# A change to a kernel

A Trainium2 kernel in raw Bass. Each change is traced through the code before it is run; then its result is given, and at the end why.

## The inputs

From the reference program:

~~~python
D_MODEL = 1024
BATCH = 1
SEQ = 512
DEPTH = 2
DEC_BATCH = 1
DEC_SEQ = 256
PAST_LEN = 128
N_META = 16
BLOCK = 128
WINDOW = 128
N_HEADS = 8
N_KV_HEADS = 2
GQA_GROUP = N_HEADS // N_KV_HEADS
HEAD_DIM = 64
Q_DIM = N_HEADS * HEAD_DIM
KV_DIM = N_KV_HEADS * HEAD_DIM
POOL_DIM = D_MODEL // 2
POOL_WINDOWS = (2, 4, 8, 16)
N_POOL_GROUPS = len(POOL_WINDOWS)
POOL_GROUP = POOL_DIM // N_POOL_GROUPS
IN_DIM = Q_DIM + 2 * KV_DIM + POOL_DIM
MIX_DIM = Q_DIM + POOL_DIM
N_FOURIER_GROUPS = 4
FOURIER_GROUP = D_MODEL // N_FOURIER_GROUPS
D_FF = 2816
N_EVEN = (DEPTH + 1) // 2
N_ODD = DEPTH // 2
EPS = 1e-6
NEG_INF = -1e30
kernel_name = "hybrid_bidir_swa_pool_fnet_encoder"
_drawn_inputs = setup_inputs
def setup_inputs(seed: int = 0) -> dict:
    key = jax.random.key(seed)
    ks = jax.random.split(key, 20)
    f32 = jnp.float32
    def nrm(k, shape, scale):
        return jax.random.normal(k, shape, f32) * scale
    def gain(k, shape):
        return 1.0 + 0.02 * jax.random.normal(k, shape, f32)
    return {
        "x_prompt": nrm(ks[0], (BATCH, SEQ, D_MODEL), 1.0),
        "x_sample": nrm(ks[1], (DEC_BATCH, DEC_SEQ, D_MODEL), 1.0),
        "meta_tokens": nrm(ks[2], (N_META, D_MODEL), 1.0),
        "norm_ffn1": gain(ks[3], (DEPTH, D_MODEL)),
        "ffn1_w_gate": nrm(ks[4], (DEPTH, D_MODEL, D_FF), D_MODEL ** -0.5),
        "ffn1_w_up": nrm(ks[5], (DEPTH, D_MODEL, D_FF), D_MODEL ** -0.5),
        "ffn1_w_down": nrm(ks[6], (DEPTH, D_FF, D_MODEL), D_FF ** -0.5),
        "norm_mix": gain(ks[7], (DEPTH, D_MODEL)),
        "w_in_ap": nrm(ks[8], (N_EVEN, D_MODEL, IN_DIM), D_MODEL ** -0.5),
        "attn_sink": nrm(ks[9], (N_EVEN, N_HEADS), 0.5),
        "pool_w": nrm(ks[10], (N_EVEN, N_POOL_GROUPS, POOL_GROUP, POOL_GROUP), POOL_GROUP ** -0.5),
        "pool_scale": gain(ks[11], (N_EVEN, POOL_DIM)),
        "w_out_ap": nrm(ks[12], (N_EVEN, MIX_DIM, D_MODEL), MIX_DIM ** -0.5),
        "w_out_fourier": nrm(ks[13], (N_ODD, D_MODEL, D_MODEL), D_MODEL ** -0.5),
        "norm_ffn2": gain(ks[14], (DEPTH, D_MODEL)),
        "ffn2_w_gate": nrm(ks[15], (DEPTH, D_MODEL, D_FF), D_MODEL ** -0.5),
        "ffn2_w_up": nrm(ks[16], (DEPTH, D_MODEL, D_FF), D_MODEL ** -0.5),
        "ffn2_w_down": nrm(ks[17], (DEPTH, D_FF, D_MODEL), D_FF ** -0.5),
        "norm_final": gain(ks[18], (D_MODEL,)),
    }
def setup_inputs(seed=0):
    import zlib
    import numpy as np
    out = dict(_drawn_inputs(seed))
    spreads = {}
    factors = {'norm_ffn1': 5.222,
     'norm_mix': 3.657,
     'attn_sink': 60.352,
     'pool_scale': 5.024,
     'norm_ffn2': 6.078,
     'norm_final': 8.391}
    for name, (base, spread) in spreads.items():
        noise = np.random.default_rng([zlib.crc32(name.encode()), seed]).standard_normal(out[name].shape)
        drawn = base * np.exp(spread * noise) if base else spread * noise
        out[name] = __import__('jax').numpy.asarray(drawn.astype(out[name].dtype))
    for name, factor in factors.items():
        out[name] = (out[name] * factor).astype(out[name].dtype)
    return out
~~~

## The kernel

This version passes the check below. Parts that the changes do not touch are left out, as marked.

~~~python
from contextlib import ExitStack
from dataclasses import dataclass
import numpy as np
import concourse.bass as bass
from concourse import mybir
from concourse.alu_op_type import AluOpType as ALU
P = 128
D_MODEL, D_FF, N_META = 1024, 2816, 16
L_PROMPT, L_SAMPLE = 512 + N_META, 256 + N_META
SEQS = ((0, L_PROMPT), (L_PROMPT, L_SAMPLE))
T = L_PROMPT + L_SAMPLE
TH = T // 2
KD = D_MODEL // P
# ... lines 14 to 51 left out
FOLD = [L // 2 + 2 for _, L in SEQS]
# ... lines 53 to 56 left out
NORMS = ("ffn1_0", "mix_0", "ffn2_0", "ffn1_1", "mix_1", "ffn2_1", "final")
# ... lines 58 to 66 left out
FFN_COLS = [sum(n for _, n in bank_runs[0]) for bank_runs in FFN_TOKENS]
# ... lines 68 to 71 left out
CHUNK_OF = [c for c, n in enumerate(CHUNKS) for _ in range(n)]
# ... lines 73 to 79 left out
DOWN_ADDS = (("A", 0, 0), ("B", 1, 1), ("A", 0, 1), ("B", 0, 1), ("A", 1, 1), ("C", 0, 0), ("A", 1, 0))
# ... lines 81 to 119 left out
GU = [[0] * FF_TILES for _ in range(N_FFN)]
DS = [[[0] * GROUPS for _ in range(PLAIN_CHUNK)] for _ in range(N_FFN)]
# ... lines 122 to 137 left out
def plan_raw(what, cols, kind="raw"):
    load = plan_load(what, cols)
    LAST_UNIT[load] = len(W_UNITS)
    W_UNITS.append(Unit(kind, {kind: load}, 0, cols))
    return len(W_UNITS) - 1
def plan_strassen(what):
# ... lines 144 to 151 left out
    for name, kind in (("A11", "S3"), ("A21", "S3"), ("A22", "S1"), ("A12", "S4")):
        LAST_SUM[of[name]] = SUM_AT[first + WEIGHT_OF.index(kind)]
# ... lines 154 to 190 left out
    LAST_UNIT[_n] = len(W_UNITS) - 1
plan_ffn(3)
N_UNITS = len(W_UNITS)
LOW_BY_DMA = [n for n, u in enumerate(W_UNITS) if u.kind[0] == "A" and n >= GU[0][1]]
LOW_AT = {n: sum(1 for o in LOW_BY_DMA[:i + 1] if o % NS == n % NS) for i, n in enumerate(LOW_BY_DMA)}
NEGATIVE_AT = {n: i + 1 for i, n in enumerate(LOW_BY_DMA)}
def due(n):
    return n - 1.5 if n in LOW_AT else n
HI_ORDER = sorted(range(N_UNITS), key=due)
HI_AT = {n: i + 1 for i, n in enumerate(HI_ORDER)}
LO_AT, _n = [], 0
for _u in range(N_UNITS):
    _n += _u not in LOW_AT
# ... lines 204 to 210 stand in the diff
    return N_FORM * f + TILES[f].index(m) + 1
def sum_form_at(f, name):
    return N_FORM * f + KD + SUMS.index(name) + 1
def added_at(f, name):
    order = SUMS if f in EARLY else ("T1", "T2", "N4", "T3")
    return len(SUMS) * f + order.index(name) + 1
def strassen_before(J):
    f, j = divmod(J, FF_TILES)
    return f * (FF_TILES - LEAD) + max(0, j - LEAD)
def act_at(f, c, k, name):
    return N_ACT * f + len(ACT_FORMS) * (2 * c + k) + ACT_FORMS.index(name) + 1
def plain_act_at(f, t):
    return N_ACT * f + len(ACT_FORMS) * N_PAIRS + t + 1
def act_sum_at(f, c, k, name):
    return len(ACT_SUMS) * (N_PAIRS * f + 2 * c + k) + ACT_SUMS.index(name) + 1
# ... lines 226 to 229 left out
def down_bank(d, name, mu):
    return {"A": 4 + 2 * (d % 2), "B": 2, "C": 0}[name] + mu
# ... lines 232 to 239 left out
def build(nc, x, gains, sinks, ident_in, alibi_in, alibi_end_in, sink_end_in, edges_in, pool_w_in,
# ... lines 241 to 245 left out
    def sb(name, shape, dt=f32):
        return ctx.enter_context(nc.sbuf_tensor(name, shape, dt))
# ... lines 248 to 250 left out
        own.close()
        return out
    def sem(name):
        return ctx.enter_context(nc.semaphore(name))
    def as32(ap):
        return ap.bitcast(f32)
    h = sb("h", [P, KD, T])
    raw = sb("raw", [P, RING * QUARTER])
    w_hi = sb("w_hi", [P, NS, QUARTER], f32r)
    gain = sb("gain", [P, len(NORMS) * KD + 4])
    sink = sb("sink", [P, N_HEADS])
    ident = sb("ident", [P, P])
    ones = sb("ones", [P, P])
    minus_half = sb("minus_half", [P, KD])
# ... lines 265 to 270 stand in the diff
        ("xf_hi", [P, 7, KP, TH], f32r), ("xf_lo", [P, 7, KP, TH], f32r),
        ("act_hi", [P, 7, 2, TH], f32r), ("act_lo", [P, 7, 2, TH], f32r),
        ("g0", [P, T], f32), ("g1", [P, T], f32), ("up", [P, T], f32), ("p5", [P, TH], f32)])
    gate = (g0, g1)
    (w_sum, _, xf32, _, act32, square_g, sum_sq_g) = scope([
        ("w_sum", [P, NS, QUARTER], f32),
        ("xfh32", [P, 7, KP, TH], f32), ("xf32", [P, 7, KP, TH], f32),
        ("acth32", [P, 7, 2, TH], f32), ("act32", [P, 7, 2, TH], f32),
        ("square_g", [P, T], f32), ("sum_sq_g", [P, T], f32)])
    (_, plain_hi_act, _, plain_lo_act) = scope([
        ("before_ph", [P, WL + 2 * XF], f32), ("plain_hi_act", [P, CMAX, T], f32r),
        ("fill_ph", [P, AC - CMAX * T], f32), ("plain_lo_act", [P, CMAX, T], f32r)])
    (_, plain_act_h32, _, plain_act) = scope([
        ("before_p32", [P, WL + 2 * XF], f32), ("plain_act_h32", [P, CMAX, T], f32),
        ("fill_p32", [P, AC - CMAX * T], f32), ("plain_act", [P, CMAX, T], f32)])
    (_, square_x1, square_x2, _, sum_sq_x, square_x0) = scope([
# ... lines 287 to 293 left out
    (_, xn_hi, xn_lo, q_sb, k_sb, v_sb, u_pad, v_tok, alibi_end, sink_end, q_end, _, mx_hi, mx_lo) = scope([
# ... lines 295 to 301 left out
    (_, prob_t, score, row_max, neg_max, sink_d, row_sum, sink_e, rden) = scope([
# ... lines 303 to 307 left out
    (_, pool_a, pool_b, _, pool_w, _, alibi, edges) = scope([
# ... lines 309 to 315 left out
    (_, y_hi, y_lo, yx_hi, yx_lo, _, fx_hi, fx_lo, cs_hi, cs_lo, pd0_hi, pd0_lo, pd1_hi, pd1_lo, pd2_hi, pd2_lo,
# ... lines 317 to 327 left out
    (_, pd3_hi, pd3_lo, _, dft_hi, dft_lo) = scope([
# ... lines 329 to 333 left out
    banks = ctx.enter_context(nc.psum_tensor("banks", [P, 8, 512], f32))
    AUX, STAT = 6, 6
# ... lines 336 to 382 left out
    setup_done = sem("setup_done")
    stat_done = sem("stat_done")
    var_done = sem("var_done")
# ... lines 386 to 389 left out
    end_stat = sem("end_stat")
    end_var = sem("end_var")
    end_rstd = sem("end_rstd")
    end_diag = sem("end_diag")
    end_bcast = sem("end_bcast")
    y_done = sem("y_done")
    y_out = sem("y_out")
    block = ctx.enter_context(nc.Block())
    def norm_of(stage):
        return NORMS.index(stage)
    def sums_of(i, n):
        return (squares_x[n % 3], sum_sq_x) if NORMS[i] in NORM_FFN else (square_g, sum_sq_g)
    def norm_of_ffn(f):
# ... lines 403 to 408 stand in the diff
        engine.wait_ge(raw_full[LOADS[load].place], LOADS[load].full)
    def raw_cols(u):
        at = LOADS[u.of[u.kind]].at + u.at
        return raw[:, at:at + u.cols]
    def quarter(u, name):
        at = LOADS[u.of[name]].at
        return raw[:, at:at + QUARTER]
    def table(r, cols, rows=P):
        at = LOADS[TABLES[r]].at
        return raw[0:rows, at:at + cols]
    def token_parts(f):
        out = []
        for half, bank_runs in enumerate(FFN_TOKENS[f]):
# ... lines 422 to 438 left out
    def _(sp):
        def load(n):
            x = LOADS[n]
            for before in x.over:
                if before in TABLES:
                    sp.wait_ge(table_done, TABLES.index(before) + 1)
                if LAST_UNIT.get(before) in LOW_AT:
                    sp.wait_ge(w_hi_done, HI_AT[LAST_UNIT[before]])
                elif before in LAST_UNIT:
                    sp.wait_ge(w_ready, LO_AT[LAST_UNIT[before]])
                if before in LAST_SUM:
                    sp.wait_ge(sum_made, LAST_SUM[before])
            sp.dma_start(raw[:, x.at:x.at + x.cols], source(x.what)).then_inc(raw_full[x.place], 16)
# ... lines 452 to 460 stand in the diff
            sp.dma_start(dst[:, :], src[:, :]).then_inc(const_in, 16)
        for n in range(4, len(LOADS)):
            load(n)
            if LOADS[n].what == ("w_in", 9):
                sp.wait_ge(stat_done, norm_of("mix_0") + 1)
                sp.dma_start(sink_end[:, 0:4], sink_end_in[:, :]).then_inc(mix_in, 16)
                for dst, src in ((alibi, alibi_in), (alibi_end, alibi_end_in), (edges, edges_in),
                                 (pool_w, pool_w_in)):
                    sp.dma_start(dst[:].rearrange("p a b -> p (a b)") if len(dst.shape) == 3 else
                                 dst[:].rearrange("p a b c d -> p (a b c d)"), src[:, :]).then_inc(mix_in, 16)
        for half, (t0, t1) in enumerate(END_TOKENS):
            for m in range(KD):
                sp.wait_ge(y_done, half * KD + m + 1)
# ... lines 474 to 507 left out
    CD_ORDER = [("cd", 0), ("cd", 1), ("pd", 0), ("cd", 2), ("pd", 1), ("cd", 3), ("pd", 2),
# ... lines 509 to 511 left out
    FIRST_CD = (0, 1, 2, 3, 4, 5, 7)
    def cd_bank(cd):
        return FIRST_CD[cd] if cd < len(FIRST_CD) else cd % 4
# ... lines 515 to 527 left out
    def _(pool):
        nc.gpsimd.memset(ones[:, :], 1.0).then_inc(setup_done, 1)
        nc.gpsimd.memset(minus_half[:, :], -0.5).then_inc(setup_done, 1)
        pool.wait_ge(setup_done, 2)
        def power(i):
            pool.wait_ge(var_done, i + 1)
            if i == norm_of("mix_1"):
                for s, (rows, at) in enumerate(FT):
                    c = slice(0, 5) if s == 0 else slice(5, 8)
                    last = nc.gpsimd.tensor_tensor(rstd_tok[0:rows, c], var[0:rows, c],
                                                   minus_half[0:rows, c], ALU.pow)
            else:
                last = nc.gpsimd.tensor_tensor(rstd_tok[0:100, :], var[0:100, :],
                                               minus_half[0:100, :], ALU.pow)
# ... lines 542 to 554 left out
        def network(f, name):
            first = GU[f][0] + (6 if f in EARLY else 8)
            low_parts(GU[f][0], first)
            power(norm_of(name))
# ... lines 559 to 563 left out
        power(norm_of("mix_0"))
# ... lines 565 to 598 left out
        power(norm_of("mix_1"))
# ... lines 600 to 611 left out
        cd = 0
        for kind, g in CD_ORDER:
            if kind == "cd":
                cd += 1
                pool.wait_ge(cd_done, 8 * cd)
                for (dst, src) in ((yx_hi, y_hi), (yx_lo, y_lo)):
                    for s, (rows, _) in enumerate(FT):
# ... lines 619 to 628 left out
        for half in range(2):
            pool.wait_ge(end_var, half + 1)
            c = slice(4 * half, 4 * half + 4)
            nc.gpsimd.tensor_tensor(rstd_tok[0:END_STAT, c], var[0:END_STAT, c], minus_half[0:END_STAT, c], ALU.pow)\
                .then_inc(end_rstd, 1)
    @block.scalar
    def _(act):
        A = nc.scalar
        made = [0]
        def weight_hi(n):
# ... lines 639 to 650 left out
            if n in LOW_AT:
                A.activation(w_lo[:, n % NS, 0:u.cols], source, ACT.Copy, scale=-1.0).then_inc(negative_done, 1)
            A.activation(w_hi[:, n % NS, 0:u.cols], source, ACT.Copy).then_inc(w_hi_done, 1)
# ... lines 654 to 657 left out
        def table_part(r):
            loaded(act, TABLES[r])
            if r == 0:
                act.wait_ge(act_ready, 3 * N_ACT)
                A.activation(dft_hi[:, :, :], table(r, 2 * DCOL).rearrange("p (a b) -> p a b", a=2),
                             ACT.Copy).then_inc(table_hi, 1)
            else:
# ... lines 665 to 667 left out
                A.activation(cs_hi[0:rows, a:b], table(r, b - a, rows), ACT.Copy).then_inc(table_hi, 1)
        def squares(i, n, m):
            square, sum_sq = sums_of(i, n)
            if n == 0:
                if i:
                    act.wait_ge(stat_done, i)
                A.activation(sum_sq[:, :], h[:, m, :], ACT.Square).then_inc(sq_done, 1)
            else:
                ahead = 3 if NORMS[i] in NORM_FFN else 1
                if n > ahead:
                    act.wait_ge(sum_done, 7 * i + n - ahead)
                A.activation(square[:, :], h[:, m, :], ACT.Square).then_inc(sq_done, 1)
        def plain_hi(i, m):
            A.activation(plain_of(i)[0][:, m, :], h[:, m, :], ACT.Copy,
                         scale=gain[:, i * KD + m:i * KD + m + 1]).then_inc(xn_hi_done, 1)
        def block_high(f, m):
            i, k = norm_of_ffn(f), m // 2
            for half, c, t, n in token_parts(f):
                name = (("B11", "B12"), ("B21", "B22"))[m % 2][half]
                last = A.activation(xf_hi[:, FORM_AT[name], k, c:c + n], h[:, m, t:t + n], ACT.Copy,
                                    scale=gain[:, i * KD + m:i * KD + m + 1])
            last.then_inc(form_hi, 1)
        def t1_gain(f):
            i, C, at = norm_of_ffn(f), FFN_COLS[f], FORM_AT["T1"]
            act.wait_ge(form_added, added_at(f, "T1"))
            for k in range(KP):
                last = A.activation(xf32[:, at, k, 0:C], xf32[:, at, k, 0:C], ACT.Copy,
                                    scale=gain[:, i * KD + 2 * k:i * KD + 2 * k + 1])
            last.then_inc(t1_gained, 1)
        def form_high(f, name):
            C, at = FFN_COLS[f], FORM_AT[name]
            if name == "T1":
                act.wait_ge(t1_gained, f + 1)
            else:
                act.wait_ge(form_added, added_at(f, name))
            if name == "N4":
                act.wait_ge(unit_done, GU[f][LEAD - 1] + LEAD_OF[LEAD - 1].index("A21") + 1)
                source = n4
            else:
                source = xf32[:, at, :, :]
            A.activation(xf_hi[:, at, :, 0:C], source[:, :, 0:C], ACT.Copy).then_inc(form_hi, 1)
        def norm_tile(i, m):
            if NORMS[i] in NORM_FFN:
                f = NORM_FFN[NORMS[i]]
                block_high(f, m)
# ... lines 713 to 721 stand in the diff
                    squares(norm_of_ffn(f), n, TILES[f][n])
        def silu(J):
            W, g = 2 * FFN_COLS[J // FF_TILES], gate[J % FF_TILES % 2]
            act.wait_ge(scaled, SCALED_AT[J])
            A.activation(g[:, 0:W], g[:, 0:W], ACT.Silu).then_inc(silu_done, 1)
        def act_high(J):
            f, j = divmod(J, FF_TILES)
            t, W = j - CHUNK_AT[PLAIN_CHUNK], 2 * FFN_COLS[f]
            act.wait_ge(prod_done, J + 1)
            A.activation(plain_hi_act[:, t, 0:W], plain_act[:, t, 0:W], ACT.Copy).then_inc(act_hi_done, 1)
        def act_form_high(J, name):
            f, j = divmod(J, FF_TILES)
            c = CHUNK_OF[j]
            k, C, at, source = (j - CHUNK_AT[c]) // 2, FFN_COLS[f], ACT_AT[name], ACT32_AT[name]
# ... lines 736 to 740 left out
            A.activation(act_hi[:, at:at + n, k, 0:C], act32[:, source:source + n, k, 0:C], ACT.Copy)\
                .then_inc(act_hi_done, 1)
        def lead(f):
            n0, n1, J = GU[f][0], GU[f][1], f * FF_TILES
            early = f in EARLY
            weights_to(n0)
            if early:
# ... lines 748 to 764 left out
            if early:
                silu(J)
            weights_to(n1 + 1)
            if early:
# ... lines 769 to 772 left out
            if early:
# ... lines 774 to 779 left out
            if not early:
                act_form_high(J, "T1")
        def end_square(D, step):
            i, (half, m) = norm_of("final"), divmod(step, KD)
# ... lines 784 to 789 left out
            for part, c, t, n in token_parts(ENDING[0]):
                if part == half:
                    last = A.activation(dst[:, half * END_COLS + c:half * END_COLS + c + n], h[:, m, t:t + n],
# ... lines 793 to 801 left out
        def ffn(f, norm_after):
# ... lines 803 to 805 left out
            for c, n_tiles in enumerate(CHUNKS):
                split = c < PLAIN_CHUNK
                for j in range(max(LEAD, CHUNK_AT[c]), CHUNK_AT[c] + n_tiles):
# ... lines 809 to 816 left out
                    A.activation(g[:, 0:C], banks[:, acc, 0:C], ACT.Copy).then_inc(copied, 1)
# ... lines 818 to 823 left out
                    A.activation(p5[:, 0:C], banks[:, SUM53, 0:C], ACT.Copy).then_inc(copied, 1)
                    weights_to(n0 + 2)
                    act.wait_ge(unit_done, n0 + 3)
                    A.activation(g[:, C:W], banks[:, acc, 0:C], ACT.Copy).then_inc(copied, 1)
# ... lines 828 to 835 left out
                    A.activation(up[:, C:W], banks[:, acc, 0:C], ACT.Copy).then_inc(copied, 1)
                    if t % 2 and split:
                        act_form_high(J - 1, "T1")
                    if last:
                        act.wait_ge(scaled, SCALED_AT[J] - 1)
                        A.activation(g[:, C:W], g[:, C:W], ACT.Silu).then_inc(silu_half, 1)
# ... lines 842 to 849 left out
                    if last:
                        act.wait_ge(scaled, SCALED_AT[J])
                        A.activation(g[:, 0:C], g[:, 0:C], ACT.Silu).then_inc(silu_done, 1)
# ... lines 853 to 869 left out
            if f == ENDING[0]:
                ending(D)
                return
            for m in range(KD):
                n = DN[f][m]
                weights_to(n, limit)
                if m:
                    act.wait_ge(down_added, D + m)
                    norm_tile(norm_after, m - 1)
                weights_to(n + 1, limit)
            if f == 2:
                table_part(0)
            else:
# ... lines 883 to 893 stand in the diff
            weights_to(WIN[r])
            weights_to(WIN[r] + 1)
        weights_to(WOUT[0])
        for i, (s0, L, t, rows) in enumerate(ATT_TILES):
            act.wait_ge(v_tok_ps, i + 1)
            A.activation(v_tok[0:rows, i, :], banks[0:rows, 6 + i % 2, 0:P], ACT.Copy)\
                .then_inc(v_tok_done, 1)
        def exp_pair(q, first):
            rows = UNITS[4 * q].rows
            k0, k1 = keys_of(UNITS[4 * q].tile)
            act.wait_ge(neg_done, q + 1)
            for c in (first, first + 1):
                u = 4 * q + c
                A.activation(score[0:rows, u % SCORES, 0:k1 - k0],
# ... lines 908 to 910 left out
            if first:
                act.wait_ge(sinkd_done, q + 1)
                A.activation(sink_e[0:rows, q % 2, :], sink_d[0:rows, q % 2, :], ACT.Exp)\
                    .then_inc(sink_e_done, 1)
        def pooled_out(g):
            act.wait_ge(pool_ps, g + 1)
            sc = gain[:, len(NORMS) * KD + g:len(NORMS) * KD + g + 1]
            A.activation(two(u_pad[:, g, 0:T]), slot(2 + g % 2), ACT.Copy, scale=sc).then_inc(pool_even, 1)
        def prob_copy(u):
# ... lines 920 to 925 left out
            if kr:
                A.activation(prob_of(x, full)[0:kr], banks[0:kr, 4 + u % 2, full * P:full * P + x.rows],
                             ACT.Copy).then_inc(prob_t_done, 1)
            A.activation(prob_of(x, slice(0, full)),
                         banks[:, 4 + u % 2, 0:full * P].rearrange("p (j r) -> p j r", r=P)[:, :, 0:x.rows],
                         ACT.Copy).then_inc(prob_t_done, 1)
        def out_hi(at):
            s0, L, t, rows = ATT_TILES[ATT_ORDER[at]]
            act.wait_ge(tile_out, at + 1)
            A.activation(mx_hi[:, 0:4, s0 + t:s0 + t + rows],
                         banks[:, 6 + at % 2, 0:4 * rows].rearrange("p (k r) -> p k r", k=4),
                         ACT.Copy).then_inc(mix_hi_done, 1)
# ... lines 938 to 949 left out
        for at in range((NQ - 2) // 2, len(ATT_TILES)):
            out_hi(at)
        for g in range(4):
            if g == 1:
                act.wait_ge(pool_odd, 2)
            A.activation(mx_hi[:, 4 + g, :], u_pad[:, g, 0:T], ACT.Copy).then_inc(mix_hi_done, 1)
        for m in range(KD):
# ... lines 957 to 959 left out
            norm_tile(norm_of("ffn2_0"), m)
        ffn(1, norm_of("ffn1_1"))
        ffn(2, norm_of("mix_1"))
        table_part(1)
        table_part(2)
        act.wait_ge(rstd_tok_done, norm_of("mix_1") + 1)
        cd = pd = 0
        for kind, g in CD_ORDER:
            if kind == "cd":
                for i, (t0, rows, s) in enumerate(FT_TILES):
                    act.wait_ge(cd_ps, cd + 1)
                    if g >= 2 and i == 0:
                        act.wait_ge(yx_done, 4 * (g - 1))
                    A.activation(y_hi[0:rows, g % 2, i, :], banks[0:rows, cd_bank(cd), 0:DCOL], ACT.Copy,
                                 scale=rstd_tok[0:rows, i:i + 1]).then_inc(cd_hi, 1)
                    cd += 1
                if g == 0:
                    table_part(3)
            elif kind == "pd":
                for part in range(2):
                    act.wait_ge(pd_ps, pd + 1)
                    A.activation(pd_hi_of[g][:, part, :], banks[:, 4 + pd % 4, 0:NF], ACT.Copy)\
                        .then_inc(pd_hi, 1)
                    pd += 1
            else:
                act.wait_ge(pd_ps, pd + 1)
                A.activation(px_hi[0:MX, :], banks[0:MX, 4 + pd % 4, 0:NF], ACT.Copy)\
                    .then_inc(pd_hi, 1)
        weights_to(WF[0] + 1)
        for m in range(KD):
            weights_to(WF[m] + 4 if m < KD - 2 else WF[m] + 3)
            act.wait_ge(four_added, m + 1)
            norm_tile(norm_of("ffn2_1"), m)
        ffn(3, norm_of("final"))
    @block.vector
    def _(dve):
# ... lines 996 to 1039 left out
        def add_square(i, n):
            square, sum_sq = sums_of(i, n)
            if n:
                dve.wait_ge(sq_done, i * KD + n + 1)
                if n > 1:
                    dve.wait_ge(sum_done, 7 * i + n - 1)
                V.tensor_tensor(sum_sq[:, :], sum_sq[:, :], square[:, :], ALU.add).then_inc(sum_done, 1)
        def plain_lo(i, m):
            dve.wait_ge(xn_hi_done, PLAIN.index(i) * KD + m + 1)
# ... lines 1049 to 1090 left out
        def form_low(f, name):
            C, at = FFN_COLS[f], FORM_AT[name]
            dve.wait_ge(form_hi, sum_form_at(f, name))
            if name == "T1":
                dve.wait_ge(form_added, added_at(f, "T2"))
            elif name == "T2":
                dve.wait_ge(form_added, len(SUMS) * (f + 1))
            source = n4 if name == "N4" else xf32[:, at, :, :]
            V.tensor_tensor(xf_lo[:, at, :, 0:C], source[:, :, 0:C], as32(xf_hi[:, at, :, 0:C]),
                            ALU.subtract).then_inc(form_ready, 1)
        def norm_tile(i, m):
            if NORMS[i] in NORM_FFN:
                f = NORM_FFN[NORMS[i]]
                block_low(f, m)
# ... lines 1105 to 1113 stand in the diff
                    add_square(norm_of_ffn(f), n)
        def variance(i):
            dve.wait_ge(stat_done, i + 1)
            if i == norm_of("mix_1"):
                for s, (rows, at) in enumerate(FT):
                    c = slice(0, 5) if s == 0 else slice(5, 8)
                    last = V.tensor_scalar(var[0:rows, c], banks[0:rows, STAT, c], 1.0 / D_MODEL,
                                           EPS, ALU.mult, ALU.add)
            else:
                last = V.tensor_scalar(var[0:100, :], banks[0:100, STAT, 0:KD], 1.0 / D_MODEL, EPS,
                                       ALU.mult, ALU.add)
            last.then_inc(var_done, 1)
        def diagonal(i):
# ... lines 1127 to 1132 left out
        def spread(i):
            b = BCAST_NORMS.index(i) + 1
            dve.wait_ge(bcast_done, b)
            cols = FFN_COLS[NORM_FFN[NORMS[i]]] if NORMS[i] in NORM_FFN else TH
# ... lines 1137 to 1152 left out
        def ffn(f, norm_before, norm_after):
# ... lines 1154 to 1219 left out
            def down_adds(c, g, q):
                d, (name, row, half) = down_at(f, c, g), DOWN_ADDS[q]
                for mu in range(2):
# ... lines 1223 to 1229 left out
                    m, bank = 4 * g + 2 * mu + row, down_bank(d, name, mu)
# ... lines 1231 to 1233 left out
                    for _, c0, t, n in parts:
                        last = V.scalar_tensor_tensor(h[:, m, t:t + n], banks[:, bank, c0:c0 + n], 0.5,
                                                      h[:, m, t:t + n], ALU.mult, ALU.add)
                    last.then_inc(strassen_added, 1)
            def plain_gate(j, J):
                base, n = plain_bank(j), GU[f][j]
                kinds = LEAD_OF[j]
                dve.wait_ge(unit_done, n + kinds.index("A12") + 1)
                V.tensor_tensor(two(gate[j % 2][:, 0:W]), banks[:, base:base + 2, 0:C], two(rstd[:, 0:W]),
                                ALU.mult).then_inc(scaled, 1)
                dve.wait_ge(unit_done, n + kinds.index("A22") + 1)
                V.tensor_tensor(two(up[:, 0:W]), banks[:, base + 2:base + 4, 0:C], two(rstd[:, 0:W]),
                                ALU.mult).then_inc(up1_done, 1)
            def lead():
                n0, n1, J = GU[f][0], GU[f][1], f * FF_TILES
                early = f in EARLY
                weights_to(n0)
                if early:
# ... lines 1252 to 1274 left out
                if early:
# ... lines 1276 to 1279 left out
                if early:
# ... lines 1281 to 1286 left out
                if early:
# ... lines 1288 to 1295 left out
                if early:
# ... lines 1297 to 1300 left out
            def end_add(step):
                i, (half, m) = norm_of("final"), divmod(step, KD)
# ... lines 1303 to 1326 left out
            def end_scale(half, m):
                i = norm_of("final")
# ... lines 1329 to 1461 left out
                    add_to_h(f, m - 1).then_inc(down_added, 1)
                    norm_tile(norm_after, m - 1)
                weights_to(n + 1, limit)
            n = DN[f][KD - 1] + 2
            if f == 2:
                table_part(0)
            dve.wait_ge(unit_done, n)
            add_to_h(f, KD - 1).then_inc(down_added, 1)
            if f != 2:
                weights_to(n)
            norm_tile(norm_after, KD - 1)
            if f != 1:
                variance(norm_after)
# ... lines 1475 to 1481 stand in the diff
        spread(norm_of("mix_0"))
        for r in range(N_IN):
            s = r % 2
            dve.wait_ge(unit_done, WIN[r] + 2)
            if r < 4:
                cut = L_PROMPT - TH
                V.tensor_tensor(u_pad[:, r, PAD:PAD + TH], banks[:, 2 * s, 0:TH], rstd[:, 0:TH],
                                ALU.mult)
                V.tensor_tensor(u_pad[:, r, PAD + TH:PAD + L_PROMPT], banks[:, 2 * s + 1, 0:cut],
                                rstd[:, TH:L_PROMPT], ALU.mult)
                V.tensor_tensor(u_pad[:, r, POOL_AT[1]:POOL_AT[1] + L_SAMPLE],
                                banks[:, 2 * s + 1, cut:TH], rstd[:, L_PROMPT:T],
                                ALU.mult).then_inc(in_evac, 1)
# ... lines 1495 to 1560 left out
        def pooled_out(g):
            dve.wait_ge(pool_ps, g + 1)
            sc = gain[:, len(NORMS) * KD + g:len(NORMS) * KD + g + 1]
# ... lines 1564 to 1573 left out
        for at in range((NQ - 4) // 2, len(ATT_TILES)):
# ... lines 1575 to 1579 left out
        for m in range(KD):
# ... lines 1581 to 1584 left out
            norm_tile(norm_of("ffn2_0"), m)
            if m < KD - 1:
                weights_to(WOUT[m] + 3)
        ffn(1, norm_of("ffn2_0"), norm_of("ffn1_1"))
        ffn(2, norm_of("ffn1_1"), norm_of("mix_1"))
        table_part(1)
        table_part(2)
        cd = pd = 0
        for kind, g in CD_ORDER:
            if kind == "cd":
                for i, (t0, rows, s) in enumerate(FT_TILES):
                    dve.wait_ge(cd_hi, cd + 1)
                    V.scalar_tensor_tensor(y_lo[0:rows, g % 2, i, :], banks[0:rows, cd_bank(cd), 0:DCOL],
                                           rstd_tok[0:rows, i:i + 1], as32(y_hi[0:rows, g % 2, i, :]),
                                           ALU.mult, ALU.subtract).then_inc(cd_done, 1)
                    cd += 1
# ... lines 1601 to 1614 left out
        for m in range(KD):
# ... lines 1616 to 1626 left out
            dve.wait_ge(even_added, 4 * (m + 1))
            c0 = 0
            for s0, L in SEQS:
                half = L // 2 + 1
                fwd, bwd = h[:, m, s0:s0 + half], h[:, m, s0 + half:s0 + L]
                V.tensor_tensor(fwd, odd[:, c0:c0 + half], fwd, ALU.add)
                last = V.tensor_tensor(bwd, bwd, odd[:, c0 + half - 2:c0:-1], ALU.subtract)
                c0 += L // 2 + 2
            last.then_inc(four_added, 1)
            if m < KD - 2:
                weights_to(WF[m] + 5)
            norm_tile(norm_of("ffn2_1"), m)
        ffn(3, norm_of("ffn2_1"), norm_of("final"))
# ... lines 1640 to 1645 stand in the diff
                ins = M.matmul(out, a, b, start=first and j == 0, stop=last and j == 2)
            return ins
        def token_halves(bank, lhs, rhs_hi, rhs_lo, cols, first, last):
            for j, (a, b) in enumerate(((lhs[0], rhs_hi), (lhs[0], rhs_lo), (lhs[1], rhs_hi))):
                for half in range(2):
                    ins = M.matmul(banks[:, bank + half, 0:cols], a,
                                   b[:, half * cols:(half + 1) * cols],
                                   start=first and j == 0, stop=last and j == 2)
            return ins
        def weights(n, k, rows=P):
            s = n % NS
            return w_hi[0:rows, s, k * P:(k + 1) * P], w_lo[0:rows, s, k * P:(k + 1) * P]
        def weights_ready(n):
# ... lines 1659 to 1663 left out
        def square_block(n, bank, x_hi, x_lo, before=None):
            for kt in range(KD):
# ... lines 1666 to 1669 left out
                ins = token_halves(bank, weights(n + kt // KP, kt % KP), x_hi[:, kt, :], x_lo[:, kt, :],
# ... lines 1671 to 1673 left out
        def statistics(i):
            pe.wait_ge(sum_done, 7 * i + 7)
            pe.wait_ge(setup_done, 2)
            tiles = [(100 * k, 100) for k in range(KD)]
            if i == norm_of("mix_1"):
                tiles = [(t0, rows) for t0, rows, _ in FT_TILES]
            for k, (t0, rows) in enumerate(tiles):
                ins = M.matmul(banks[0:rows, STAT, k:k + 1], sums_of(i, 0)[1][:, t0:t0 + rows], ones[:, 0:1],
                               start=True, stop=True)
            ins.then_inc(stat_done, 1)
        def broadcast(i):
            pe.wait_ge(diag_done, BCAST_NORMS.index(i) + 1)
            halves = FFN_TOKENS[NORM_FFN.get(NORMS[i], 1)]
            for half, bank_runs in enumerate(halves):
                c = 0
                for t, n in bank_runs:
                    ins = M.matmul(banks[:, AUX + half, c:c + n], ones[0:100, :],
# ... lines 1691 to 1693 left out
        def ffn(f, norm_before):
            C = FFN_COLS[f]
            def product(j, q):
# ... lines 1697 to 1699 left out
                if q == 0 and j in CHUNK_AT and j:
                    pe.wait_ge(strassen_added, added_down(down_at(f, CHUNK_OF[j], 0) - 1, PRODUCTS.index("P2"), 1))
                if name == "P1":
                    bank = j % 2
                    pe.wait_ge(up1_done, J - 1)
                elif name == "P5":
                    bank = SUM53
                    if j > LEAD:
                        pe.wait_ge(g2_done, S)
                elif name == "P2":
                    bank = OWN2
                    if j > LEAD:
                        pe.wait_ge(g1_done, S)
                elif name == "P3":
                    bank = SUM53
                    pe.wait_ge(copied, 4 * S + 2)
                else:
                    bank = j % 2
# ... lines 1718 to 1722 left out
                out = banks[:, bank, 0:C]
                for k in range(KP):
                    a_hi, a_lo = weights(n, k)
                    b_hi, b_lo = xf_hi[:, at, k, 0:C], xf_lo[:, at, k, 0:C]
                    M.matmul(out, a_hi, b_hi, start=fresh and k == 0, stop=False, skip_group_check=True)
                    M.matmul(out, a_hi, b_lo, start=False, stop=False, skip_group_check=True)
                    ins = M.matmul(out, a_lo, b_hi, start=False, stop=k == KP - 1, skip_group_check=True)
                ins.then_inc(unit_done, 1)
            def plain_unit(j, u):
                n, kind = GU[f][j] + u, LEAD_OF[j][u]
                bank = plain_bank(j) + (2 if kind[1] == "2" else 0)
                forms = ("B11", "B12") if kind[2] == "1" else ("B21", "B22")
                weights_ready(n)
                for k in range(KP):
# ... lines 1737 to 1739 left out
                    for p in range(3):
                        for half, name in enumerate(forms):
                            at = FORM_AT[name]
                            b = (xf_hi if p != 1 else xf_lo)[:, at, k, 0:C]
                            ins = M.matmul(banks[:, bank + half, 0:C], a_lo if p == 2 else a_hi, b,
# ... lines 1745 to 1747 left out
            def end_statistics(half):
                pe.wait_ge(sum_done, 7 * norm_of("final") + 6 * (half + 1))
                for part, source in enumerate((sum_sq_g, square_g)):
                    if part:
                        pe.wait_ge(sq_done, norm_of("final") * KD + KD * (half + 1))
                    for k in range(4):
                        at = half * END_COLS + k * END_STAT
                        ins = M.matmul(banks[0:END_STAT, half, k:k + 1], source[:, at:at + END_STAT], ones[:, 0:1],
                                       start=part == 0 and k == 0, stop=part == 1, skip_group_check=True)
                ins.then_inc(end_stat, 1)
            def end_broadcast(half):
                pe.wait_ge(end_diag, half + 1)
                M.matmul(banks[:, 2 + half, 0:END_COLS], ones[0:END_STAT, :],
                         diag[0:END_STAT, half * END_COLS:(half + 1) * END_COLS], start=True, stop=True)\
                    .then_inc(end_bcast, 1)
            def down_group(c, g):
# ... lines 1764 to 1766 left out
                for q, name in enumerate(PRODUCTS):
                    weights_ready(n0 + q)
                    form, fresh = FORM_OF[q], name in ("P1", "P5", "P2")
                    for mu in range(2):
# ... lines 1771 to 1775 left out
                        elif name == "P5":
                            pe.wait_ge(strassen_added, added_down(d - 1, PRODUCTS.index("P3"), 1))
                        elif name == "P2" and g == 0:
                            pe.wait_ge(up1_done, J)
                        elif name == "P2":
                            pe.wait_ge(strassen_added, added_down(d - 1, PRODUCTS.index("P2"), 1))
                        elif not fresh:
                            read = {"P6": "P1", "P3": "P5", "P7": "P6", "P4": "P7"}[name]
                            pe.wait_ge(strassen_added, added_down(d, PRODUCTS.index(read), mu))
                        out = banks[:, down_bank(d, DOWN_ADDS[q][0], mu), 0:C]
                        for k in range(2):
# ... lines 1787 to 1792 left out
                            M.matmul(out, a_hi, b_hi, start=fresh and k == 0, stop=False, skip_group_check=True)
                            M.matmul(out, a_hi, b_lo, start=False, stop=False, skip_group_check=True)
                            ins = M.matmul(out, a_lo, b_hi, start=False, stop=k == 1, skip_group_check=True)
                        ins.then_inc(unit_done if mu else down_part, 1)
            def ending(c):
                D = f * KD
                for step, n0 in enumerate(DN[f]):
# ... lines 1800 to 1802 left out
                    pe.wait_ge(down_added, D - 1 if step < 2 else D if step < 4 else D + step - 3)
                    t, cols = 0, slice(half * C, half * C + C)
                    out = banks[:, 4 + step % 4, 0:C]
                    for part, n_part in enumerate(parts_of(CHUNKS[c])):
                        weights_ready(n0 + part)
                        for k in range(n_part):
                            if step == 0:
                                pe.wait_ge(act_ready, plain_act_at(f, t))
                            ins = triple(out, weights(n0 + part, k),
                                         (plain_hi_act[:, t, cols], plain_lo_act[:, t, cols]),
                                         t == 0, t == CHUNKS[c] - 1)
                            t += 1
                        ins.then_inc(unit_done, 1)
                    if step == KD:
# ... lines 1817 to 1827 stand in the diff
                broadcast(i)
            for u in range(4):
                if u == 2:
                    pe.wait_ge(rstd_done, BCAST_NORMS.index(i) + 1)
                plain_unit(1, u)
                if not early and u == 0:
                    broadcast(i)
            for c, n_tiles in enumerate(CHUNKS):
                for j in range(max(LEAD, CHUNK_AT[c]), CHUNK_AT[c] + n_tiles):
                    for q in range(7):
                        product(j, q)
                if c < PLAIN_CHUNK:
                    for g in range(GROUPS):
                        down_group(c, g)
# ... lines 1842 to 1844 left out
            for m in range(KD):
                D = f * KD + m
                if m < 2:
                    pe.wait_ge(strassen_added, 2 * len(DOWN_ADDS) * N_DOWN * (f + 1))
                if D >= 2:
                    pe.wait_ge(down_added, D - 1)
                t = 0
                for part, n_part in enumerate(parts_of(CMAX)):
                    n = DN[f][m] + part
                    weights_ready(n)
                    for k in range(n_part):
                        if m == 0:
                            pe.wait_ge(act_ready, plain_act_at(f, t))
                        ins = token_halves(4 + 2 * (m % 2), weights(n, k), plain_hi_act[:, t, :],
                                           plain_lo_act[:, t, :], C, t == 0, t == CMAX - 1)
# ... lines 1860 to 1867 stand in the diff
        square_block(WIN[1], 2, xn_hi, xn_lo, lambda kt: broadcast(norm_of("mix_0")) if kt == 4 else None)
        for r in range(2, N_IN):
            pe.wait_ge(in_evac, r - 1)
            square_block(WIN[r], 2 * (r % 2), xn_hi, xn_lo)
        pe.wait_ge(in_evac, N_IN)
        def scores(u):
            x = UNITS[u]
            s0, L, t, rows = ATT_TILES[x.tile]
            k0, k1 = keys_of(x.tile)
            part = slice(64 * x.side, 64 * x.side + 64)
            if x.full:
                q = q_sb[part, x.head, s0 + t:s0 + t + rows]
            else:
                pe.wait_ge(q_end_done, 2)
                q = q_end[part, x.at - (len(ATT_TILES) - 2)].rearrange("p h r -> p (h r)")
            M.matmul(banks[0:x.rows, u % 4, 0:k1 - k0], q,
                     k_sb[part, s0 + k0:s0 + k1], start=True, stop=True).then_inc(score_ps, 1)
        def transposes(u):
# ... lines 1886 to 1891 left out
            for j in range((k1 - k0 + P - 1) // P):
                kr = min(P, k1 - k0 - j * P)
                ins = M.transpose(banks[0:kr, 4 + u % 2, j * P:j * P + rows],
# ... lines 1895 to 1897 left out
        def times_v(at):
# ... lines 1899 to 1908 left out
            for j in range(n):
                kr = min(P, k1 - k0 - j * P)
                for side in range(2):
                    part = slice(64 * side, 64 * side + 64)
                    p = prob_t[0:kr, at % 2, side, j].rearrange("p h r -> p (h r)")
                    ins = M.matmul(banks[part, 6 + at % 2, 0:4 * rows], v_tok[0:kr, tile0 + j, part],
# ... lines 1915 to 1920 left out
        def pooled(g):
# ... lines 1922 to 1924 left out
            M.matmul(banks[:, b, 0:TH], pool_w[:, g, :], u_pad[:, g, PAD:PAD + TH], start=True, stop=True)
            M.matmul(banks[:, b + 1, 0:cut], pool_w[:, g, :], u_pad[:, g, PAD + TH:PAD + L_PROMPT],
                     start=True, stop=True)
            M.matmul(banks[:, b + 1, cut:TH], pool_w[:, g, :],
# ... lines 1929 to 1931 left out
        for i, (s0, L, t, rows) in enumerate(ATT_TILES):
            if i >= 2:
                pe.wait_ge(v_tok_done, i - 1)
            M.transpose(banks[0:rows, 6 + i % 2, 0:P], v_sb[:, s0 + t:s0 + t + rows], ident[:, :])\
# ... lines 1936 to 1950 left out
        for u in range(AHEAD, NU + AHEAD, 2):
# ... lines 1952 to 1960 left out
            if v - 3 in LAST_OF:
                times_v(LAST_OF.index(v - 3))
        for at in range(len(ATT_TILES) - 2, len(ATT_TILES)):
            times_v(at)
        pe.wait_ge(prob_t_done, TCOUNT[-1])
        pe.wait_ge(mix_ready, len(ATT_TILES))
        for m in range(KD):
            if m >= 2:
                pe.wait_ge(out_added, m - 1)
            square_block(WOUT[m], 4 + 2 * (m % 2), mx_hi, mx_lo,
                         lambda kt: pe.wait_ge(mix_ready, len(ATT_TILES) + 4) if m == 0 and kt == 4 else None)
        ffn(1, norm_of("ffn2_0"))
        ffn(2, norm_of("ffn1_1"))
        pe.wait_ge(table_done, 1)
        pe.wait_ge(down_added, 3 * KD)
        cd = pd = 0
# ... lines 1977 to 1982 stand in the diff
                        if i == 0:
                            pe.wait_ge(xn_ready, KD + 2 * g + kt + 1)
                        x_pair = (fx_hi[:, 2 * g + kt, t0:t0 + rows], fx_lo[:, 2 * g + kt, t0:t0 + rows])
                        ins = triple(banks[0:rows, cd_bank(cd), 0:DCOL], x_pair,
                                     (dft_hi[:, kt, :], dft_lo[:, kt, :]), kt == 0, kt == 1)
                    ins.then_inc(cd_ps, 1)
                    cd += 1
                    if cd == 3:
                        statistics(norm_of("mix_1"))
            else:
                parts = range(2) if kind == "pd" else range(1)
                for part in parts:
                    if pd == 0:
# ... lines 1996 to 2003 left out
                    for s in range(2):
                        tiles = [i for i, x_ in enumerate(FT_TILES) if x_[2] == s]
                        rows = FT[s][0]
                        for i in tiles:
                            if kind == "pd":
                                a, b = y_hi[0:rows, g % 2, i, part * P:(part + 1) * P], \
                                    y_lo[0:rows, g % 2, i, part * P:(part + 1) * P]
                                out = banks[:, 4 + pd % 4, c0:c0 + FOLD[s]]
                            else:
                                a, b = yx_hi[0:rows, i, :], yx_lo[0:rows, i, :]
                                out = banks[0:MX, 4 + pd % 4, c0:c0 + FOLD[s]]
                            at = cs_at(i, part)
                            ins = triple(out, (a, b), (cs_hi[0:rows, at:at + FOLD[s]],
                                                       cs_lo[0:rows, at:at + FOLD[s]]),
                                         i == tiles[0], i == tiles[-1])
# ... lines 2019 to 2024 stand in the diff
            if m >= 2:
                pe.wait_ge(four_added, m - 1)
            even, odd_ps = banks[:, 4 + 2 * s, 0:NF], banks[:, 5 + 2 * s, 0:NF]
            n = WF[m]
            weights_ready(n)
            for g in range(4):
                ins = triple(even, weights(n, g), (pd_hi_of[g][:, 0, :], pd_lo_of[g][:, 0, :]), g == 0, False)
            ins.then_inc(unit_done, 1)
            weights_ready(n + 1)
            triple(even, weights(n + 1, 0, MX), (px_hi[0:MX, :], px_lo[0:MX, :]), False, True)\
                .then_inc(unit_done, 1)
            weights_ready(n + 2)
            for g in range(4):
# ... lines 2038 to 2040 left out
        ffn(3, norm_of("ffn2_1"))
# ... lines 2042 to 2058 left out
def edge_table():
    out = np.ones((4, 2, 2, PAD))
    for g, w in enumerate(POOL_WINDOWS):
        for s, (_, L) in enumerate(SEQS):
# ... lines 2063 to 2095 left out
def kernel(**inputs):
# ... lines 2097 to 2113 left out
    def pairs(blocks):
        n, _, cols = blocks.shape
# ... lines 2116 to 2161 left out
~~~

## The check

Each version is built for the chip and then run in the instruction-level simulator with its race detector on. The run must end, and the outputs must be finite and agree with the reference within bounds. A version can fail by a data race, a semaphore race, a deadlock, NaN or inf, wrong values, a read of memory that it has not written, or a refusal by the build. The simulator fills memory that was never written with NaN and refuses most reads of bytes that still belong to an earlier tile.

## Change 1, to the kernel above

~~~diff
--- before.py
+++ after.py
@@ -204,7 +204,7 @@
     LO_AT.append(_n)
 TILES = ((0, 2, 4, 6, 1, 3, 5, 7),) + (tuple(range(KD)),) * (N_FFN - 1)
 EARLY = (1, 2)
-WARM_UP = 20
+WARM_UP, WARM_SQUARES, WARM_NORM, WARM_RESULTS = 20, 16, 36, 16
 SUMS = ("T1", "T2", "T3", "N4")
 N_FORM = KD + len(SUMS)
 def block_at(f, m):
@@ -265,6 +265,7 @@
     rstd = sb("rstd", [P, T])
     var = sb("var", [P, KD])
     rstd_tok = sb("rstd_tok", [P, KD])
+    unused = sb("unused", [P, KD])
     WL, XF, AC = NS * QUARTER, 7 * KP * TH, 7 * 2 * TH
     (w_lo, xf_hi, xf_lo, act_hi, act_lo, g0, g1, up, p5) = scope([
         ("w_lo", [P, NS, QUARTER], f32r),
@@ -403,6 +404,8 @@
         return NORMS.index(("ffn1_0", "ffn2_0", "ffn1_1", "ffn2_1")[f])
     def plain_of(i):
         return (xn_hi, xn_lo) if i == NORMS.index("mix_0") else (fx_hi, fx_lo)
+    def last_square(i, m):
+        return i == NORMS.index("mix_1") and m == KD - 1
     BCAST_NORMS = [0, 1, 2, 3, 5, 6]
     PLAIN = [norm_of("mix_0"), norm_of("mix_1")]
     def loaded(engine, load):
@@ -452,9 +455,8 @@
         sp.dma_start(gain[:, :], gains[:, :]).then_inc(gain_in, 16)
         for n, m in enumerate(TILES[0]):
             sp.dma_start(h[:, m, :], x[:, m * T:(m + 1) * T]).then_inc(h_in[m], 16)
-            if n == 1:
-                load(0)
-                load(1)
+            if n in (0, 3):
+                load(n // 3)
         load(2)
         load(3)
         for dst, src in ((sink, sinks), (ident, ident_in)):
@@ -713,9 +715,12 @@
                 if f in EARLY:
                     squares(i, m, m)
             else:
+                if last_square(i, m):
+                    squares(i, m, m)
                 if i != norm_of("final"):
                     plain_hi(i, m)
-                squares(i, m, m)
+                if not last_square(i, m):
+                    squares(i, m, m)
         def late_squares(f, n0, n1):
             if f not in EARLY:
                 for n in range(n0, n1):
@@ -883,11 +888,13 @@
                 weights_to(DN[f][KD - 1] + 2)
             act.wait_ge(down_added, D + KD)
             norm_tile(norm_after, KD - 1)
+        act.wait_ge(setup_done, 2)
+        A.activation(unused[:, :], minus_half[:, :], ACT.Copy)
         act.wait_ge(gain_in, 16)
         for n, m in enumerate(TILES[0]):
             act.wait_ge(h_in[m], 16)
             norm_tile(0, m)
-            if n in (1, 5):
+            if n in (0, 4):
                 weights_to(n // 4 - 4)
         ffn(0, norm_of("mix_0"))
         for r in range(N_IN):
@@ -1105,9 +1112,12 @@
                 if f in EARLY:
                     add_square(i, m)
             else:
+                if last_square(i, m):
+                    add_square(i, m)
                 if i != norm_of("final"):
                     plain_lo(i, m)
-                add_square(i, m)
+                if not last_square(i, m):
+                    add_square(i, m)
         def late_squares(f, n0, n1):
             if f not in EARLY:
                 for n in range(n0, n1):
@@ -1475,7 +1485,7 @@
         dve.wait_ge(gain_in, 16)
         for n, m in enumerate(TILES[0]):
             norm_tile(0, m)
-            if n in (1, 5):
+            if n in (0, 4):
                 weights_to(n // 4 - 3)
         ffn(0, norm_of("ffn1_0"), norm_of("mix_0"))
         diagonal(norm_of("mix_0"))
@@ -1640,6 +1650,9 @@
     @block.tensor
     def _(pe):
         M = nc.tensor
+        def warm(n, bank, at=0):
+            for _ in range(n):
+                M.matmul(banks[:, bank, at:at + P], ones[:, :], ones[:, :], start=True, stop=True)
         def triple(out, lhs, rhs, first, last):
             (a_hi, a_lo), (b_hi, b_lo) = lhs, rhs
             for j, (a, b) in enumerate(((a_hi, b_hi), (a_hi, b_lo), (a_lo, b_hi))):
@@ -1817,11 +1830,15 @@
                         end_statistics(0)
                     if step == KD + 2:
                         end_broadcast(0)
+                warm(WARM_SQUARES, 3)
                 end_statistics(1)
+                warm(WARM_SQUARES, 0)
                 end_broadcast(1)
             i, early = norm_before, f in EARLY
             for u in range(4):
                 plain_unit(0, u)
+                if u == 3 and not early:
+                    warm(WARM_SQUARES, 7)
                 if u == (1 if early else 3):
                     statistics(i)
             if early:
@@ -1860,8 +1877,7 @@
                         t += 1
                     ins.then_inc(unit_done, 1)
         pe.wait_ge(setup_done, 2)
-        for n in range(WARM_UP):
-            M.matmul(banks[:, 7, 0:P], ones[:, :], ones[:, :], start=True, stop=True)
+        warm(WARM_UP, 7)
         ffn(0, norm_of("ffn1_0"))
         square_block(WIN[0], 0, xn_hi, xn_lo, lambda kt: pe.wait_ge(xn_ready, kt + 1))
         statistics(norm_of("mix_0"))
@@ -1977,6 +1993,8 @@
         for kind, g in CD_ORDER:
             if kind == "cd":
                 for i, (t0, rows, s) in enumerate(FT_TILES):
+                    if cd == len(FIRST_CD):
+                        warm(WARM_NORM, STAT, 2 * P)
                     if cd >= len(FIRST_CD):
                         pe.wait_ge(cd_done, cd - 3)
                     for kt in range(2):
@@ -2019,6 +2037,7 @@
                         c0 += FOLD[s]
                     ins.then_inc(pd_ps, 1)
                     pd += 1
+        warm(WARM_RESULTS, 0)
         pe.wait_ge(pd_done, pd)
         for m in range(KD):
             s = m % 2
~~~

### Trace

1. The hunks, in order.
- H1: constants `WARM_SQUARES` 16, `WARM_NORM` 36, `WARM_RESULTS` 16.
- H2: SBUF `unused` [128, 8] fp32, 32 bytes per partition.
- H3: `last_square(i, m)`, true for i = 4, m = 7.
- H4: SP issues `load(0)` after h tile n = 0 and `load(1)` after n = 3; `raw_full`, `h_in`.
- H5: ScalarE `squares(4, 7, 7)` moves before `plain_hi`; `square_g`, `sq_done`, `xn_hi_done`.
- H6: ScalarE Copy `minus_half` to `unused`, after `setup_done` >= 2.
- H7: ScalarE `weights_to` at n = 0, 4; `w_hi`.
- H8: VectorE `add_square(4, 7)` moves before `plain_lo`; `sum_done`.
- H9: VectorE `weights_to` at n = 0, 4; `w_lo`, `w_ready`.
- H10: `warm(n, bank, at)` writes `banks[:, bank, at:at + 128]`.
- H11: warms on banks 3 and 0 in `ending`, bank 7 in `lead`.
- H12: the first warm-up goes through `warm`, bank 7.
- H13: warm on bank 6, columns 256:384, at cd = 7.
- H14: warm on bank 0 before `pe.wait_ge(pd_done, pd)`.

2. H2, H6, H10, H12. Both memsets increment `setup_done` by 1, so 2 is reached only with both done. `minus_half` is [128, 8], the shape of `unused`, and nothing reads `unused`. `warm` reads `ones` as fp32 [128, 128] behind `pe.wait_ge(setup_done, 2)`. Its output is 128 fp32 columns within one bank, 256:384 at most. H12 emits the same 20 matmuls as the removed loop.

3. H4, H7, H9. Arguments before: n = 1 gives -4 and n = 5 gives -3 on ScalarE. After: 0 // 4 - 4 = -4 and 4 // 4 - 4 = -3. VectorE keeps -3 and -2. Only the positions move. SP order is now gain, h0, load 0, h2, h4, h6, load 1, h1, h3, h5, h7, load 2, load 3. Can a cycle form? `load` waits only for entries of `x.over`, and the first two loads fill a fresh ring. `h_in[m]` is one semaphore per tile, and `loaded` waits for `raw_full[place]` at its own count. VectorE calls `weights_to` at the same n as ScalarE, so it never waits on a ScalarE step that sits behind VectorE work of a later n. The bodies of `weights_to` are left out.

4. H5, H8. The caller runs `act.wait_ge(down_added, D + KD)` = 24 for f = 2 before `norm_tile(4, 7)`, so `h[:, 7]` is final for both readers. `squares` keeps `act.wait_ge(sum_done, 7 * 4 + 7 - 1)` = 34, made by `add_square(4, 6)`, earlier on VectorE. `add_square(4, 7)` waits for `sq_done` >= 40 and `sum_done` >= 34, then makes 35, which `statistics(4)` wants. `plain_lo(4, 7)` waits for `xn_hi_done` >= 16, which ScalarE now reaches behind the `sum_done` >= 34 wait of `squares`. Do `square_g` and `fx_hi` share bytes? `square_g` lies over `g0`, `fx_hi` is a live matmul operand across all m, and for m = 1..6 the two were already written one after the other. Each semaphore's own increments stay in order.

5. H11, bank 7, f = 0 and 3, after `plain_unit(0, 3)`. Bank 7 is `AUX + 1`, written later by `broadcast(i)` with TensorE; the Trainium skill, "PSUM — Partial Sum Buffer", states that matmuls start and complete in program order. Who read bank 7 last on another engine? For f = 0 nobody. For f = 3: s = 1 gives `odd_ps` = bank 5 + 2 = 7, read by VectorE for m = 7 before `four_added` reaches 8. ScalarE runs `act.wait_ge(four_added, m + 1)` before `norm_tile(ffn2_1, 7)`, and `plain_unit(0, ·)` consumes the forms of tile 7 (m % 2 = 1, B21 and B22, k = 3). The wait on `form_ready` is in left-out lines 1737 to 1739. All four units of j = 0 precede the warm, so that read is ordered first. The next reader is `spread`, behind `bcast_done`. Is bank 7 an open accumulator? `plain_bank` is left out; `plain_bank(0)` spans four banks, and `statistics(i)` writes bank 6 right after, which rules out base 4.

6. H11, bank 3, before `end_statistics(1)`. `end_broadcast(half)` writes bank 2 + half, so bank 3 is unused until `end_broadcast(1)`. `ending` accumulates in 4 + step % 4. Earlier VectorE reads of bank 3 (`down_bank` "B", mu = 1) and of the product banks precede VectorE's adds counted in `down_added`. Step 15 waits for D + 12 = 36. Those adds rewrite the same h tiles after the `strassen_added` adds. The later reader waits on `end_bcast` >= 2. Bank 3 is closed.

7. H11, bank 0, after `end_statistics(1)`, which writes bank 1. Bank 0 columns 0:4 hold the half-0 sums, and the warm overwrites them. Has VectorE read them? The chain is `end_stat` 1, `end_var` 1, `pool.wait_ge(end_var, half + 1)`, `end_rstd` 1, `end_diag` 1. TensorE ran `pe.wait_ge(end_diag, 1)` in `end_broadcast(0)` at step 10. The read is complete by then. During the warm VectorE reads bank 1 for the variance, a different bank.

8. H13. cd = 0..6 use banks 0, 1, 2, 3, 4, 5, 7; cd = 7 uses 3. `statistics(4)` at cd == 3 writes bank 6, columns 0:8, and VectorE `variance(4)` then reads `banks[0:rows, 6, c]` behind `stat_done` >= 5. The warm comes before `pe.wait_ge(cd_done, 4)`. Between the statistics and the warm, tiles cd = 3..6 run with no wait: `cd >= 7` is false and `xn_ready` is waited only at i == 0. So nothing orders the warm against the variance read.

9. Does that fail? The bytes are disjoint: 0:8 read, 256:384 written. Data in 0:8 survives, since `start=True` clears bits, not data. The Trainium skill, "PSUM — Partial Sum Buffer", states that two engines on one bank and quadrant collide even at different addresses, and warns to guard by bank. The warm covers all four quadrants. Four tiles of six matmuls separate the two, and `variance` may be delayed by `plain_lo(4, 7)`. No semaphore closes this. The Trainium skill does not say whether the race detector compares bytes or banks. The check names a PSUM bank conflict among its races.

10. H14, bank 0. Banks 0..3 serve cd tiles; eight tiles per group give cd up to 31, and bank 0 last holds cd = 28. It is read by ScalarE (`cd_hi`) and VectorE (`cd_done` 29). The pd products for g = 3 read `y_hi` and `y_lo` of tiles 24..31, so they need `cd_done` >= 32; that wait stands in left-out lines 1996 to 2003. All pd products precede the warm, and pending readers use banks 4..7. The data dependence orders the read first.

11. Weighing. No deadlock, unwritten read or wrong value follows from steps 2 to 7 and 10. The one open place is H13: a TensorE write and a VectorE read in bank 6, on the same quadrants, with no ordering wait on any schedule. The byte ranges do not overlap, so a byte-level detector would let it through and the version would pass. By the bank rule it is an unguarded conflict, while every other warm has a wait chain behind it. With the offset 256 keeping the bytes apart, and a collision needing true overlap in time after 24 intervening matmuls, the forecast leans narrowly to a pass. The riskiest access is `warm(WARM_NORM, STAT, 2 * P)`, closed only by its `at:at + P` slice; a bank-conflict race is the alternative.

Verdict before the run: it passes the check (chance of passing: 57 in 100).

### Result

The version failed with a data race.

~~~text
PsumBankConflict: PSUM bank conflict (core 0): PE WRITE(banks) and the earlier DVE READ(banks) both use PSUM bank 6, partitions 0-31, and nothing orders them: the earlier instruction is DVE instruction #2407 and engine PE is only synchronized with DVE instructions through #2404.
Prior Instruction I-13845 : DVE TensorScalarPtr out=[dt.float32@var_set+5:[[8, 92], [1, 3]]] in=[dt.float32@banks_set+3077:[[4096, 92], [1, 3]], 0.0009765625, 0.000001] op0=AluOpType.mult reverse0=False op1=AluOpType.add reverse1=False apply_transpose=False is_tensor_scalar_addr=False is_scalar_tensor_tensor=False is_tensor_tensor_scan=False negate_second_output=False  update:S[var_done]++1
Current Instruction I-27956 :  PE Matmult out=[dt.float32@banks_set+3328:[[4096, 128], [1, 128]]] in=[dt.float32@ones_set:[[128, 128], [1, 128]], dt.float32@ones_set:[[128, 128], [1, 128]]] start_tensor_calc=True stop_tensor_calc=True tile_size=(128, 128) tile_position=(0, 0) 
~~~

## Trying a fix

Step 8 found this fault: the DVE read at 3077 is `variance`'s second slice, bank 6, columns 5:8, instruction #2407; the PE write at 3328 is H13's warm at column 256. PE is synchronized only through #2404. A wait on #2407's own `var_done` increment must precede the warm.

~~~diff
--- before.py
+++ after.py
@@ -1995,4 +1995,5 @@
                 for i, (t0, rows, s) in enumerate(FT_TILES):
                     if cd == len(FIRST_CD):
+                        pe.wait_ge(var_done, norm_of("mix_1") + 1)
                         warm(WARM_NORM, STAT, 2 * P)
                     if cd >= len(FIRST_CD):
~~~

The fifth `var_done` increment sits on the last variance read, so `var_done` >= 5 orders both slices before the warm. `statistics` has already issued `stat_done` 5 at cd == 3, and `variance` precedes the VectorE evacuations, so no cycle appears. Later increments come from VectorE in order. The remaining risk is a second conflict hidden by the first, most likely at the warms on banks 0, 3 or 7, whose chains rest partly on left-out lines. Chance of passing: 88 in 100.

The patched version passed the check.

The run confirms that the wait orders bank 6's read before the warm; the patched version was not run on a chip. The fault is cured, and the warm keeps its place and all 36 matmuls. Given up is any overlap of this warm with `variance`. The forecast leaned on left-out lines for the other warms; this run reported no conflict at them, but tested none alone.

## Why change 1 failed

The deciding rule: two engines in one PSUM bank and quadrant need ordering, whatever their columns; the Trainium skill, "PSUM — Partial Sum Buffer", states it. Before the change, the next printed TensorE writes to that bank came after `pe.wait_ge(cd_done, cd - 3)`, whose increments VectorE makes after `variance`. On a chip an overlap could raise a collision error and spoil `var` (not run on a chip).

The trace in hindsight. Steps 8 and 9 had the pair and the bank rule: "nothing orders the warm against the variance read". Step 11 then discounted them: "a byte-level detector would let it through" and "a collision needing true overlap in time after 24 intervening matmuls". It assumed, unchecked, that the detector might compare bytes and that distance in the queue matters. The message judges by bank, partitions and ordering, so step 11's "closed only by its `at:at + P` slice" is false: the slice closes nothing.

Step 9's last sentence is not borne out by the printed check, which lists a data race and does not name a PSUM bank conflict. An unordered same-bank pair, with no `var_done` wait printed on TensorE, was enough to forecast a data race. The count of 24 (four tiles, two kt, three matmuls) is right but orders nothing.

Step 8's remark that `xn_ready` "is waited only at i == 0" holds, as cd = 3..6 have i = 3..6. Step 1 is wrong on one name: the diff puts the bank 7 warm in the body of TensorE's `ffn`, not in `lead`. Nothing turns on it.

To carry over. When an access to PSUM is added or moved, a warm-up matmul included, find the accesses by other engines to the same bank and quadrant on either side of it, and the wait that orders each pair. A different column offset within the same bank and quadrant is no substitute, nor is the number of matmuls in between.
